# Two attention layers: chunked relative-bias, then forgetting attention, with gated projections

A Trainium2 kernel in Tile, and a series of changes to it. Each change is traced through the code, then its result is given.

The kernel runs two layers over 256 rows in 16 groups of two heads, and every large matmul uses operands split into a high and a low F32R part, three products each. `Feed` streams weight blocks on the SP queue into `raw`, ACT and VectorE split them into `hi` and `lo`, and `Unit.step` accumulates them in two PSUM banks. Attention for a group is a generator (`side_a` or `side_b`) of 11 stages, and `drive` and `project` run those stages between the matmul blocks of later units. Tiles of pool `att` have one slot per tag, and 16 slots of pool `big` hold the transposed activations and the attention outputs `oA` and `oB`. Semaphores come from tracked reads and writes; the first layer is scheduled automatically, and from the second layer's loop on `tc.manual_schedule()` keeps code order.

## The reference

~~~python
import jax, jax.numpy as jnp
from jax import lax
import numpy as np
D_MODEL = 2048
BATCH = 1
SEQ = 256
DEPTH = 2
CHUNK = 64
EXPAND = 2
D_INNER = EXPAND * D_MODEL
HEAD_DIM = 128
N_HEADS = D_INNER // HEAD_DIM
N_LEFT_CHUNKS = 8
BAND = (N_LEFT_CHUNKS + 1) * CHUNK
REL_CLIP = 256
N_REL = 2 * REL_CLIP + 1
Q_BLOCK = 128
N_A_LAYERS = DEPTH // 2
N_B_LAYERS = DEPTH - N_A_LAYERS
EPS = 1e-6
NEG_INF = -1e30
kernel_name = "yoco_chunked_relbias_forgetting_attn"
def rms_norm(x, g):
    xf = x.astype(jnp.float32)
    y = xf * lax.rsqrt(jnp.mean(xf * xf, axis=-1, keepdims=True) + EPS)
    return (y * g.astype(jnp.float32)).astype(x.dtype)
def split_heads(t):
    return t.reshape(t.shape[0], t.shape[1], N_HEADS, HEAD_DIM)
def chunked_relbias_attention(q, k, v, rel_bias):
    b, s = q.shape[0], q.shape[1]
    n_chunks = s // CHUNK
    pad = N_LEFT_CHUNKS * CHUNK
    k_pad = jnp.pad(k, ((0, 0), (pad, 0), (0, 0), (0, 0)))
    v_pad = jnp.pad(v, ((0, 0), (pad, 0), (0, 0), (0, 0)))
    qi = jnp.arange(CHUNK)[:, None]
    kj = jnp.arange(BAND)[None, :]
    rel_idx = jnp.clip(pad + qi - kj, -REL_CLIP, REL_CLIP) + REL_CLIP
    bias = rel_bias.astype(jnp.float32)[:, rel_idx]
    scale = HEAD_DIM ** -0.5
    band_pos = jnp.arange(BAND)
    def one_chunk(c):
        start = c * CHUNK
        q_c = lax.dynamic_slice_in_dim(q, start, CHUNK, axis=1)
        k_c = lax.dynamic_slice_in_dim(k_pad, start, BAND, axis=1)
        v_c = lax.dynamic_slice_in_dim(v_pad, start, BAND, axis=1)
        sc = jnp.einsum('bqhd,bkhd->bhqk', q_c, k_c).astype(jnp.float32) * scale + bias
        valid = (start + band_pos) >= pad
        sc = jnp.where(valid[None, None, None, :], sc, NEG_INF)
        p = jax.nn.softmax(sc, axis=-1).astype(v.dtype)
        return jnp.einsum('bhqk,bkhd->bqhd', p, v_c)
    out = lax.map(one_chunk, jnp.arange(n_chunks))
    return jnp.moveaxis(out, 0, 1).reshape(b, s, N_HEADS, HEAD_DIM)
def forgetting_attention(q, k, v, cum_logf_h):
    s = q.shape[1]
    scale = HEAD_DIM ** -0.5
    outs = []
    for i in range(s // Q_BLOCK):
        q0 = i * Q_BLOCK
        end = q0 + Q_BLOCK
        q_b = q[:, q0:end]
        k_b = k[:, :end]
        v_b = v[:, :end]
        sc = jnp.einsum('bqhd,bkhd->bhqk', q_b, k_b).astype(jnp.float32) * scale
        decay = cum_logf_h[:, :, q0:end, None] - cum_logf_h[:, :, None, :end]
        causal = (q0 + jnp.arange(Q_BLOCK))[:, None] >= jnp.arange(end)[None, :]
        sc = jnp.where(causal[None, None], sc + decay, NEG_INF)
        p = jax.nn.softmax(sc, axis=-1).astype(v.dtype)
        outs.append(jnp.einsum('bhqk,bkhd->bqhd', p, v_b))
    return jnp.concatenate(outs, axis=1)
def setup_inputs(seed: int = 0) -> dict:
    key = jax.random.key(seed)
    ks = jax.random.split(key, 16)
    f32 = jnp.float32
    d_scale = D_MODEL ** -0.5
    out_scale = 0.5 * D_INNER ** -0.5
    x = jax.random.normal(ks[0], (BATCH, SEQ, D_MODEL), f32)
    a_norm = 1.0 + 0.02 * jax.random.normal(ks[1], (N_A_LAYERS, D_MODEL), f32)
    a_w_in = d_scale * jax.random.normal(ks[2], (N_A_LAYERS, D_MODEL, 4 * D_INNER), f32)
    a_rel_bias = 0.1 * jax.random.normal(ks[3], (N_A_LAYERS, N_HEADS, N_REL), f32)
    a_w_out = out_scale * jax.random.normal(ks[4], (N_A_LAYERS, D_INNER, D_MODEL), f32)
    kv_norm = 1.0 + 0.02 * jax.random.normal(ks[5], (D_MODEL,), f32)
    kv_w = d_scale * jax.random.normal(ks[6], (D_MODEL, 2 * D_INNER), f32)
    f_w = d_scale * jax.random.normal(ks[7], (D_MODEL, N_HEADS), f32)
    f_b = jnp.linspace(1.0, 5.0, N_HEADS, dtype=f32) + 0.1 * jax.random.normal(ks[8], (N_HEADS,), f32)
    b_norm = 1.0 + 0.02 * jax.random.normal(ks[9], (N_B_LAYERS, D_MODEL), f32)
    b_w_in = d_scale * jax.random.normal(ks[10], (N_B_LAYERS, D_MODEL, 2 * D_INNER), f32)
    b_w_out = out_scale * jax.random.normal(ks[11], (N_B_LAYERS, D_INNER, D_MODEL), f32)
    final_norm = 1.0 + 0.02 * jax.random.normal(ks[12], (D_MODEL,), f32)
    return {"x": x, "a_norm": a_norm, "a_w_in": a_w_in, "a_rel_bias": a_rel_bias,
            "a_w_out": a_w_out, "kv_norm": kv_norm, "kv_w": kv_w, "f_w": f_w,
            "f_b": f_b, "b_norm": b_norm, "b_w_in": b_w_in, "b_w_out": b_w_out,
            "final_norm": final_norm}
def reference(x, a_norm, a_w_in, a_rel_bias, a_w_out, kv_norm, kv_w, f_w, f_b,
              b_norm, b_w_in, b_w_out, final_norm):
    b, s, _ = x.shape
    k_sh = v_sh = cum_logf_h = None
    for layer in range(DEPTH):
        if layer < N_A_LAYERS:
            h = rms_norm(x, a_norm[layer])
            q, k, v, g = jnp.split(h @ a_w_in[layer], 4, axis=-1)
            o = chunked_relbias_attention(split_heads(q), split_heads(k), split_heads(v),
                                          a_rel_bias[layer]).reshape(b, s, D_INNER)
            x = x + (o * jax.nn.silu(g)) @ a_w_out[layer]
        else:
            if layer == N_A_LAYERS:
                h_kv = rms_norm(x, kv_norm)
                k_s, v_s = jnp.split(h_kv @ kv_w, 2, axis=-1)
                k_sh, v_sh = split_heads(k_s), split_heads(v_s)
                logf = jax.nn.log_sigmoid((h_kv @ f_w + f_b).astype(jnp.float32))
                cum_logf_h = jnp.transpose(jnp.cumsum(logf, axis=1), (0, 2, 1))
            lb = layer - N_A_LAYERS
            h = rms_norm(x, b_norm[lb])
            q, g = jnp.split(h @ b_w_in[lb], 2, axis=-1)
            o = forgetting_attention(split_heads(q), k_sh, v_sh, cum_logf_h).reshape(b, s, D_INNER)
            x = x + (o * jax.nn.silu(g)) @ b_w_out[lb]
    return rms_norm(x, final_norm)
_drawn_inputs = setup_inputs
def setup_inputs(seed=0):
    import zlib
    import numpy as np
    out = dict(_drawn_inputs(seed))
    spreads = {}
    factors = {'a_norm': 8.0,
     'a_rel_bias': 8.0,
     'kv_norm': 8.0,
     'f_w': 2.932,
     'b_norm': 8.0,
     'final_norm': 2.903}
    for name, (base, spread) in spreads.items():
        noise = np.random.default_rng([zlib.crc32(name.encode()), seed]).standard_normal(out[name].shape)
        drawn = base * np.exp(spread * noise) if base else spread * noise
        out[name] = __import__('jax').numpy.asarray(drawn.astype(out[name].dtype))
    for name, factor in factors.items():
        out[name] = (out[name] * factor).astype(out[name].dtype)
    return out
~~~

## The kernel

This version passes the check below.

~~~python
import numpy as np
from contextlib import ExitStack
import concourse.bass as bass
import concourse.tile as tile
from concourse import mybir
from concourse.masks import make_identity
from concourse._compat import with_exitstack
F32 = mybir.dt.float32
F32R = mybir.dt.float32r
BF16 = mybir.dt.bfloat16
AF = mybir.ActivationFunctionType
OP = mybir.AluOpType
AX = mybir.AxisListType
P = 128
S = 256
NT = S // P
D = 2048
DI = 4096
H = 32
DH = 128
CHUNK = 64
REL = 256
NREL = 2 * REL + 1
EPS = 1e-6
NEG = -1e30
SCALE = DH ** -0.5
KD = D // P
KI = DI // P
HG = 2
NG = H // HG
GC = HG * DH
UN = 512
KB = 2
IL = 2
HN = UN // IL
SQ = 32
NQ = P // SQ
RAW = 3
SPLIT = 4
DEPTH = 3
LATE = 8
SUM_STEPS = (7, 8)
EXTRA = 2
WOVEN = [(0, 0), (1, 0)] + [(0, b) for b in range(1, 8)]
KEPT = 5
BIG = 8
TERMS = 8
HEAT = 9
WAIT = 8
A_SECOND = {0: 2, 6: 1, 7: 2}
A_FIRST = {1: 2}
A_NEXT = {0: 1, 2: 99}
B_FIRST = {0: 1, 3: 1, 5: 1, 6: 2}
B_SECOND = {0: 1, 1: 1}
B_NEXT = {0: 1, 1: 99}
FORGET_STEPS = {0: 1, 2: 1, 6: 1, 7: 1}
def r32(ap):
    return ap.bitcast(F32)
def cols(v, j):
    return v[:, :, j].rearrange("p a n -> p n a")
@with_exitstack
def trunk(ctx, tc, x, x_t, gains, a_w_in, a_rel, a_w_out, kv_w, f_w, f_b, b_w_in, b_w_out, final_norm, out):
    nc = tc.nc
    pe, act, dve, pool, sp = nc.tensor, nc.scalar, nc.vector, nc.gpsimd, nc.sync
    const = ctx.enter_context(tc.tile_pool(name="const", bufs=1))
    big = ctx.enter_context(tc.tile_pool(name="big", bufs=16))
    stream = ctx.enter_context(tc.tile_pool(name="stream", bufs=3))
    att = ctx.enter_context(tc.tile_pool(name="att", bufs=1))
    small = ctx.enter_context(tc.tile_pool(name="small", bufs=2))
    ps_acc = ctx.enter_context(tc.tile_pool(name="ps_acc", bufs=4, space=bass.MemoryType.PSUM))
    ps_at = ctx.enter_context(tc.tile_pool(name="ps_at", bufs=4, space=bass.MemoryType.PSUM))
    dram = ctx.enter_context(tc.tile_pool(name="dram", bufs=1, space=bass.MemoryType.DRAM))
    def bank(name):
        return ps_at.tile([P, 512], F32, name=name, tag="at")
    def big_tile(shape, dt, name):
        return big.tile(shape, dt, name=name, tag="big")
    xf = x.rearrange("b (t p) d -> p (b t) d", p=P)
    of = out.rearrange("b (t p) d -> p (b t) d", p=P)
    ident = const.tile([P, P], F32, name="ident")
    make_identity(nc, ident)
    gain = const.tile([P, 3 * KD], F32, name="gain")
    act.dma_start(out=gain, in_=gains)
    def heat(n):
        z = const.tile([P, P + UN], BF16, name="zeros")
        dve.memset(z, 0.0)
        ps = bank("heat")
        for i in range(n):
            pe.matmul(ps, z[:, :P], z[:, P:], start=i == 0, stop=i == n - 1)
    heat(HEAT)
    GA, GKV, GB = 0, KD, 2 * KD
    power = const.tile([P, NT], F32, name="power")
    pool.memset(power, -0.5)
    ones = const.tile([P, 1], F32, name="ones")
    pool.memset(ones, 1.0)
    def rstd_of(ssq, name):
        v = small.tile([P, NT], F32, name=f"v_{name}", tag="rs_v")
        dve.tensor_scalar(v, ssq, 1.0 / D, EPS, op0=OP.mult, op1=OP.add)
        r = const.tile([P, NT], F32, name=f"rstd_{name}")
        pool.tensor_tensor(r, v, power, op=OP.pow)
        hr = const.tile([P, NT], F32, name=f"half_{name}")
        pool.tensor_scalar(hr, r, 0.5, None, op0=OP.mult)
        return r, hr
    class Stat:
        def __init__(self, name, n):
            self.hi = [big_tile([P, BIG, S], F32R, name=f"{name}h{i}") for i in range(n // BIG)]
            self.lo = [big_tile([P, BIG, S], F32R, name=f"{name}l{i}") for i in range(n // BIG)]
        def h(self, k):
            return self.hi[k // BIG][:, k % BIG, :]
        def l(self, k):
            return self.lo[k // BIG][:, k % BIG, :]
    def advance(side, n=1):
        if side is not None:
            for _ in range(n):
                next(side, None)
    def finish(side):
        advance(side, 99)
    def split_x1(src, k, like=lambda v: v):
        hi, lo = like(x1T.h(k)), like(x1T.l(k))
        act.activation(hi, src, AF.Copy)
        dve.tensor_sub(lo, src, r32(hi))
    def split_x(dst, src_ps, k, g0, by_dve=False):
        hi, lo = dst.h(k), dst.l(k)
        gk = gain[:, g0 + k:g0 + k + 1]
        if by_dve:
            dve.tensor_scalar(hi, src_ps, gk, None, op0=OP.mult)
        else:
            act.activation(hi, src_ps, AF.Copy, scale=gk)
        dve.scalar_tensor_tensor(lo, src_ps, gk, r32(hi), op0=OP.mult, op1=OP.subtract)
    def x_to_T(src, k0):
        banks = []
        for c in range(0, 4, 2):
            ps = bank(f"xT_{k0 + c}")
            for i in range(2):
                for t in range(NT):
                    pe.transpose(ps[:, i * S + t * P:i * S + (t + 1) * P],
                                 src[t][:, (c + i) * P:(c + i + 1) * P], ident)
            banks.append(ps)
        for c in range(4):
            split_x1(banks[c // 2][:, c % 2 * S:(c % 2 + 1) * S], k0 + c)
            yield
    def mm3(acc, lhs, k, ts, hi, lo, nk, begun):
        parts = [(lhs.h(k), hi), (lhs.h(k), lo), (lhs.l(k), hi)]
        steps = [(t, i) for t in ts for i in range(3)]
        if k < KB:
            steps = [(t, i) for i in (0, 2, 1) for t in ts]
        for t, i in steps:
            x, w = parts[i]
            pe.matmul(acc[t], x[:, t * P:(t + 1) * P], w,
                      start=t not in begun, stop=k == nk - 1 and i == 2)
            begun.add(t)
    class Feed:
        def __init__(self, todo):
            self.todo = iter(todo)
            self.ready, self.loaded = [], []
            self.also, self.early = {}, []
        def load(self, spec, b, first):
            if self.early:
                raw = self.early.pop(0)
            else:
                raw = stream.tile([P, IL, KB, HN], F32, name=f"{spec['name']}_raw{b}", tag="raw", bufs=RAW)
            for j in range(KB) if first else [slice(None)]:
                if first:
                    first(j)
                sp.dma_start(out=raw[:, :, j], in_=spec["w"][b][:, :, j])
            return raw
        def begin(self, first=None):
            spec, b = next(self.todo, (None, 0))
            if spec:
                load, *splits = self.also.get((spec["name"], b), (None, None, None))
                if load:
                    load()
                self.loaded.append((spec, b, self.load(spec, b, first), splits))
        def prepare(self, ahead=True, parts=(slice(None),)):
            if not self.loaded:
                self.begin()
            if not self.loaded:
                return
            spec, b, raw, (before, behind) = self.loaded.pop(0)
            if before:
                before()
            nm, h = spec["name"], b - (spec["nk"] // KB - spec["late"])
            if 0 <= h < spec["kept"]:
                both = big_tile([P, 2, IL, KB, HN], F32R, f"{nm}_keep{b}")
                hi, lo = both[:, 0], both[:, 1]
            else:
                hi = stream.tile([P, IL, KB, HN], F32R, name=f"{nm}_hi{b}", tag="hi", bufs=SPLIT)
                lo = stream.tile([P, IL, KB, HN], F32R, name=f"{nm}_lo{b}", tag="lo", bufs=SPLIT)
            if spec["g0"] is not None:
                for j in range(KB):
                    gk = gain[:, spec["g0"] + b * KB + j:][:, :1]
                    act.activation(hi[:, :, j], raw[:, :, j], AF.Copy, scale=gk)
                    dve.scalar_tensor_tensor(lo[:, :, j], raw[:, :, j], gk, r32(hi[:, :, j]),
                                             op0=OP.mult, op1=OP.subtract)
                parts = ()
            for j in parts:
                act.activation(hi[:, :, j], raw[:, :, j], AF.Copy)
                dve.tensor_sub(lo[:, :, j], raw[:, :, j], r32(hi[:, :, j]))
            if behind:
                behind()
            self.ready.append((hi, lo))
            if ahead:
                self.refill()
        def refill(self):
            while len(self.loaded) < RAW:
                n = len(self.loaded)
                self.begin()
                if len(self.loaded) == n:
                    break
        def fill(self):
            while len(self.ready) <= DEPTH:
                n = len(self.ready)
                self.prepare()
                if len(self.ready) == n:
                    break
        def get(self):
            self.fill()
            return self.ready.pop(0)
    def spec(name, w, nk, late=0, kept=0, g0=None):
        return dict(name=name, w=w, nk=nk, late=late, kept=kept, g0=g0)
    def whole(spec):
        return [(spec, b) for b in range(spec["nk"] // KB)]
    qkvg = []
    for g in range(NG):
        qkvg.append(spec(f"aqk{g}", a_w_in[2 * g], KD))
        qkvg.append(spec(f"avg{g}", a_w_in[2 * g + 1], KD))
    woven = [(qkvg[u], b) for u, b in WOVEN]
    todo = woven + [i for i in whole(qkvg[1]) if i not in woven]
    for sp_ in qkvg[2:]:
        todo += whole(sp_)
    ao = [spec(f"ao{u}", a_w_out[u], KI) for u in range(4)]
    for sp_ in ao:
        todo += whole(sp_)
    for g in range(NG):
        qkvg.append(spec(f"bqg{g}", b_w_in[g], KD, g0=GB))
        qkvg.append(spec(f"bkv{g}", kv_w[g], KD, g0=GKV))
    bo = [spec(f"bo{u}", b_w_out[u], KI, LATE if u == 3 else 0, KEPT if u == 3 else 0) for u in range(4)]
    for sp_ in qkvg[2 * NG:]:
        todo += whole(sp_)
    ao_order = [i for sp_ in ao for i in whole(sp_)]
    bo_order = [i for sp_ in bo for i in whole(sp_)]
    bo_order.insert(KI // KB + WAIT, bo_order.pop(KI // KB - 1))
    todo += bo_order
    feed = Feed(todo)
    order = iter(qkvg)
    class Unit:
        def __init__(self, lhs, sp_):
            self.lhs, self.nk, self.late = lhs, sp_["nk"], sp_["late"]
            self.acc = [ps_acc.tile([P, UN], F32, name=f"{sp_['name']}_acc{t}", tag="acc") for t in range(NT)]
            self.held, self.left, self.begun = [], self.nk // KB, set()
        def step(self, b):
            hi, lo = feed.get()
            hold = b >= self.nk // KB - self.late
            if hold:
                self.held.append((b, hi, lo))
            for j in range(KB):
                mm3(self.acc, self.lhs, b * KB + j, range(1 if hold else NT), cols(hi, j), cols(lo, j), self.nk,
                    self.begun)
            self.left -= 1
            if not self.left:
                for b, hi, lo in self.held:
                    for j in range(KB):
                        mm3(self.acc, self.lhs, b * KB + j, [1], cols(hi, j), cols(lo, j), self.nk, self.begun)
    def unit(lhs):
        yield from rest(Unit(lhs, next(order)))
    def rest(u):
        for b in range(u.nk // KB - u.left, u.nk // KB):
            u.step(b)
            yield u.acc
    def project(lhs, order, begun, closed, sides):
        units = {}
        for sp_, b in order:
            u = int(sp_["name"][-1])
            if u not in units:
                units[u] = Unit(lhs, sp_)
            units[u].step(b)
            begun(u, b)
            for side, steps in sides:
                if steps:
                    steps[0] -= 1
                    while steps and steps[0] <= 0:
                        next(side, None)
                        steps.pop(0)
            if not units[u].left:
                more = closed(u, units[u].acc)
                if more:
                    sides.append(more)
        for side, _ in sides:
            finish(side)
    def turn(src, n, name, queues=(pool,) * NQ, home=None):
        y, z = home or [att.tile([P, NQ, n, SQ], F32, name=name + i, tag=i) for i in "YZ"]
        dve.transpose(y, src.rearrange("p n (j u) -> p j n u", u=SQ))
        for i in range(NQ):
            for j in range(NQ):
                queues[j].dma_start(out=r32(z)[j * SQ:(j + 1) * SQ, i],
                                    in_=y[i * SQ:(i + 1) * SQ, j])
        return r32(z)
    def evac_scaled(acc, c0, c1, rs, dst):
        for t in range(NT):
            act.activation(dst[:, t], acc[t][:, c0:c1], AF.Copy, scale=rs[:, t:t + 1])
    def split_pairs(many):
        out = []
        for srcs, tag in many:
            nt = srcs[0].shape[1]
            out.append([att.tile([P, len(srcs), nt * P], F32R, name=f"{tag}{x}", tag=f"{tag}{x}") for x in "hl"])
        for k in range(len(many[0][0])):
            for (srcs, _), (hi, lo) in zip(many, out):
                h, l = (v[:, k].rearrange("p (t i u) -> p t i u", t=srcs[k].shape[1], u=SQ) for v in (hi, lo))
                act.activation(h, srcs[k], AF.Copy)
                dve.tensor_sub(l, srcs[k], r32(h))
        return out
    def split(srcs, tag):
        return split_pairs([(srcs, tag)])[0]
    def dot3(out_, a, b, start=True, stop=True):
        pe.matmul(out_, a[0], b[0], start=start, stop=False)
        pe.matmul(out_, a[0], b[1], start=False, stop=False)
        pe.matmul(out_, a[1], b[0], start=False, stop=stop)
    def attention(g, biases, qk, vg, half, ocat, queues=(pool,) * NQ, home=None):
        z = turn(qk.rearrange("p t (c d) -> p (t c) d", d=DH), NT * 2 * HG, "qk", queues, home)
        qkT = z.rearrange("p i (t c) u -> p c t i u", t=NT)
        yield
        bias1, bias0 = biases()
        yield
        (kh, kl), (qh, ql) = split_pairs([([qkT[:, HG + i] for i in range(HG)], "wide"),
                                          ([qkT[:, i, 1:] for i in range(HG)], "q1")])
        q0 = att.tile([P, HG, P], F32, name="q0", tag="oT")
        act.activation(q0.rearrange("p h (i u) -> p h i u", u=SQ),
                       qkT[:, :HG, 0], AF.Copy)
        yield
        s1p = bank("s1p")[:, :].rearrange("p (i s) -> p i s", i=HG)
        s0p = bank("s0p")[:, :HG * P].rearrange("p (i s) -> p i s", i=HG)
        for i in range(HG):
            dot3(s1p[:, i], (qh[:, i], ql[:, i]), (kh[:, i], kl[:, i]))
        for i in range(HG):
            pe.matmul(s0p[:, i], q0[:, i], qkT[:, HG + i, 0], start=True, stop=True)
        NB = 1 + NT
        sg = att.tile([P, HG * NB + NT * HG, P], F32, name="sg", tag="R")
        sv = sg[:, :HG * NB].rearrange("p (i c) k -> p i (c k)", i=HG)
        nm = small.tile([P, NT, HG], F32, name="nm")
        sm = small.tile([P, NT, HG], F32, name="sm")
        for t, sp_, s_, bias in ((1, s1p, sv[:, :, P:], bias1), (0, s0p, sv[:, :, :P], bias0)):
            dve.scalar_tensor_tensor(s_, sp_, SCALE, bias, op0=OP.mult, op1=OP.add)
            dve.tensor_reduce(nm[:, t], s_, axis=AX.X, op=OP.max, negate=True)
            for i in range(HG):
                act.activation(s_[:, i], s_[:, i], AF.Exp, bias=nm[:, t, i:i + 1],
                               accum_out=sm[:, t, i:i + 1])
            if t:
                yield
        yield
        c = small.tile([P, NT, HG], F32, name="csc")
        dve.reciprocal(c, sm)
        dve.tensor_mul(c, c, half[:, :, None].to_broadcast([P, NT, HG]))
        (vh, vl, v1), gs = vg()
        for t in range(NT):
            for i in range(HG):
                act.activation(sg[:, HG * NB + t * HG + i], gs[:, t, i * DH:(i + 1) * DH], AF.Copy,
                               scale=c[:, t, i:i + 1])
        yield
        z = turn(sg, HG * NB + NT * HG, "sg")
        pT = z[:, :, :HG * NB].rearrange("p i (h c) u -> p h c i u", h=HG)
        gT = z[:, :, HG * NB:].rearrange("p i (t h) u -> p h t i u", t=NT)
        yield
        ph, pl = split([pT[:, i, :NT] for i in range(HG)], "wide")
        yield
        op = bank("op").rearrange("p (i s) -> p i s", i=HG)
        for i in range(HG):
            cols = slice(i * DH, (i + 1) * DH)
            dot3(op[:, i], (vh[:, cols], vl[:, cols]), (ph[:, i], pl[:, i]), i == 0, False)
        for i in range(HG):
            pe.matmul(op[:, i, P:], v1[:, i * DH:(i + 1) * DH], pT[:, i, NT], start=False, stop=i == HG - 1)
        yield
        oT = att.tile([P, HG, S], F32, name="oT", tag="oT")
        for i in range(HG):
            dve.tensor_mul(*(v[:, i].rearrange("p (t i u) -> p t i u", t=NT, u=SQ) for v in (oT, op)), gT[:, i])
        h0 = g * HG
        hi = ocat.hi[h0 // BIG][:, h0 % BIG:h0 % BIG + HG, :]
        lo = ocat.lo[h0 // BIG][:, h0 % BIG:h0 % BIG + HG, :]
        act.activation(hi, oT, AF.Copy)
        dve.tensor_sub(lo, oT, r32(hi))
        yield
    def v_split(acc, c0, rs):
        hi = att.tile([P, GC], F32R, name="vh")
        lo = att.tile([P, GC], F32R, name="vl")
        v1 = att.tile([P, GC], F32, name="v1")
        src = acc[0][:, c0:c0 + GC]
        act.activation(hi, src, AF.Copy, scale=rs[:, 0:1])
        dve.scalar_tensor_tensor(lo, src, rs[:, 0:1], r32(hi), op0=OP.mult, op1=OP.subtract)
        act.activation(v1, acc[1][:, c0:c0 + GC], AF.Copy, scale=rs[:, 1:2])
        return hi, lo, v1
    def rows(n, name):
        return att.tile([P, NT, n], F32, name=name, tag="R")
    def gate_from(acc, c0, half):
        gs = att.tile([P, NT, GC], F32, name="gs")
        for t in range(NT):
            th = gs[:, t]
            act.activation(th, acc[t][:, c0:c0 + GC], AF.Tanh, scale=half[:, t:t + 1])
            dve.scalar_tensor_tensor(gs[:, t], th, 1.0, acc[t][:, c0:c0 + GC], op0=OP.add, op1=OP.mult)
        return gs
    first = [big_tile([P, 2, IL, KB, HN], F32, name=f"first{i}") for i in range(2)]
    feed.early += [first[i][:, j] for i in range(2) for j in range(2)]
    sq = [big_tile([P, BIG, S], F32, name="sq0"), first[1].rearrange("p r a j n -> p (r a j) n")]
    turned = big_tile([P, 2, NQ, 2 * HG * NT, SQ], F32, name="turned")
    home = [turned[:, i] for i in range(2)]
    xT = Stat("xT", KD)
    xr, homes = {}, iter(["wideh", "tb", "widel", "oT", "gs", "R", "Y", "Z", "wideh"])
    def load_xT(k0, k1):
        xr[k0] = att.tile([P, k1 - k0, S], F32, name=f"xr{k0}", tag=next(homes))
        sp.dma_start(out=xr[k0], in_=x_t[:, k0:k1])
    def split_xT(k0, k1, by_dve=False):
        for k in range(k0, k1):
            split_x(xT, xr[k0][:, k - k0], k, GA, by_dve=by_dve)
    def square(k0, k1):
        act.activation(sq[k0 // BIG][:, k0 % BIG:k0 % BIG + k1 - k0], xr[k0], AF.Square)
    def norm_a():
        for v in sq:
            for k in (0, 4):
                dve.tensor_add(v[:, k:k + 2], v[:, k:k + 2], v[:, k + 2:k + 4])
            dve.tensor_add(v[:, :2], v[:, :2], v[:, 4:6])
            dve.tensor_add(v[:, 0], v[:, 0], v[:, 1])
            yield
        ps = bank("ssq")
        for t in range(NT):
            for i in (1, 0):
                pe.matmul(ps[:, t:t + 1], sq[i][:, 0, t * P:(t + 1) * P], ones, start=i == 1, stop=i == 0)
        rs.extend(rstd_of(ps[:, :NT], "a"))
        yield
    def halves():
        for j in range(KB):
            split_xT(j, j + 1, not j)
            yield j
    for i in range(1, KD // KB):
        feed.also[qkvg[0]["name"], i] = (lambda k=i * KB: load_xT(k, k + KB),
                                         lambda k=i * KB: split_xT(k, k + KB),
                                         lambda k=i * KB: square(k, k + KB))
    feed.also[qkvg[0]["name"], 0] = (None, None, lambda: [square(j, j + 1) for j in range(KB)])
    load_xT(0, 1)
    feed.begin(lambda j: load_xT(1, 2) if j else None)
    feed.prepare(False, halves())
    for i in range(2 * EXTRA - 1):
        feed.begin(None if i else lambda j: None)
        feed.prepare(False, range(KB))
    for _ in range(RAW):
        feed.begin()
    oA = Stat("oA", KI)
    def side_a(g, accs):
        tb = att.tile([P, HG, S], F32, name="tb", tag="tb")
        for lo_, hi_, c0 in ((0, CHUNK, CHUNK), (CHUNK, P, 0)):
            sp.dma_start(out=tb[lo_:hi_, :, c0:], in_=bass.AP(
                tensor=a_rel.tensor, offset=a_rel.offset + g * HG * NREL + REL + 1 - P + lo_ + c0,
                ap=[[1, hi_ - lo_], [NREL, HG], [1, S - c0]]))
        def biases():
            pool.memset(tb[:CHUNK, :, :CHUNK], NEG)
            return tb[:, :, ::-1], tb[:, :, P - 1::-1]
        qk = rows(UN, "qk")
        evac_scaled(accs["qk"], 0, UN, rsA, qk)
        yield
        def vg():
            return accs["v"], accs["g"]
        yield from attention(g, biases, qk, vg, halfA, oA, (pool, pool, pool, act), home)
    def close_vg(accs):
        accs["v"] = v_split(accs["vg"], 0, rsA)
        accs["g"] = gate_from(accs["vg"], GC, halfA)
    def drive(gen, side, steps, hooks={}, old=None, old_steps={}):
        acc = None
        for i, acc in enumerate(gen):
            advance(old, old_steps.get(i, 0))
            advance(side, steps.get(i, 0))
            if i in hooks:
                hooks[i]()
        return acc
    def woven_units():
        us = [Unit(xT, next(order)) for _ in range(2)]
        norm = norm_a()
        for i, (u, b) in enumerate(WOVEN):
            us[u].step(b)
            if i in SUM_STEPS:
                next(norm)
        finish(norm)
        return us
    rs, prev = [], None
    for g in range(NG):
        if g == 1:
            pass
        accs = {}
        if g:
            accs["qk"] = drive(unit(xT), prev, A_FIRST)
            vg = unit(xT)
        else:
            first, second = woven_units()
            rsA, halfA = rs
            accs["qk"], vg = first.acc, rest(second)
        old, prev = prev, side_a(g, accs)
        advance(prev)
        accs["vg"] = drive(vg, prev, A_SECOND, {}, old, A_NEXT)
        close_vg(accs)
    x1d = dram.tile([P, NT, D], F32, name="x1d")
    ssq1 = const.tile([P, NT, 4], F32, name="ssq1")
    x1T = Stat("x1T", KD)
    def x1_to_T(xin, u):
        z = turn(xin.rearrange("p t (c d) -> p (t c) d", d=P), NT * 4, "xin")
        xinT = z.rearrange("p i (t c) u -> p c t i u", t=NT)
        yield
        for i in range(4):
            for t in range(NT):
                split_x1(xinT[:, i, t], u * 4 + i,
                         lambda v: v[:, t * P:(t + 1) * P].rearrange("p (i u) -> p i u", u=SQ))
            yield
    xins = {}
    def load_xin(src, u):
        xins[u] = att.tile([P, NT, UN], F32, name="xin", tag="R")
        sp.dma_start(out=xins[u], in_=src[:, :, u * UN:(u + 1) * UN])
    last = []
    fw = big_tile([P, KD, H], F32, name="fw")
    fwp = big_tile([P, KD, 2, H], F32R, name="fwp")
    fb = const.tile([P, H], F32, name="fb")
    def load_forget():
        sp.dma_start(out=fw, in_=f_w.rearrange("(k p) h -> p k h", p=P))
        sp.dma_start(out=fb, in_=bass.AP(tensor=f_b.tensor, offset=f_b.offset, ap=[[0, P], [1, H]]))
    def split_forget():
        dve.tensor_mul(fw, fw, gain[:, GKV:GKV + KD][:, :, None].to_broadcast([P, KD, H]))
        act.activation(fwp[:, :, 0], fw, AF.Copy)
        dve.tensor_sub(fwp[:, :, 1], fw, r32(fwp[:, :, 0]))
    def ao_begun(u, b):
        if b == 11:
            load_xin(xf, u)
        if u == 3 and b == 2:
            load_forget()
        if u == 3 and b == 7:
            split_forget()
    def ao_closed(u, acc):
        cs, xin = slice(u * UN, (u + 1) * UN), xins.pop(u)
        for t in range(NT):
            dve.tensor_add(xin[:, t], acc[t], xin[:, t])
            sp.dma_start(out=x1d[:, t, cs], in_=xin[:, t])
        more = x1_to_T(xin, u) if u < 3 else x_to_T([xin[:, t] for t in range(NT)], u * 4)
        if u < 3:
            next(more)
        for t in range(NT):
            act.activation(att.tile([P, UN], F32, name="junk", tag="tb"), xin[:, t], AF.Square,
                           accum_out=ssq1[:, t, u:u + 1])
        if u < 3:
            return more, [8, 1, 1, 1]
        last.append(more)
    project(oA, ao_order, ao_begun, ao_closed, [(prev, [1, 1, 7, 2, 1])])
    tot1 = const.tile([P, NT], F32, name="tot1")
    dve.tensor_reduce(tot1, ssq1, axis=AX.X, op=OP.add)
    rsB, halfB = rstd_of(tot1, "b")
    cum = const.tile([P, NT, H], F32, name="cum")
    cumd = dram.tile([H, S], F32, name="cumd")
    def forget():
        zp = bank("zp")[:2 * H, :S]
        for k in range(KD):
            both = fwp[:, k].rearrange("p a h -> p (a h)")
            pe.matmul(zp, both, x1T.h(k), start=k == 0, stop=False)
            pe.matmul(zp, both, x1T.l(k), start=False, stop=k == KD - 1)
        cTs = const.tile([2 * H, S], F32, name="cTs")
        act.activation(cTs, zp, AF.Copy)
        zT = cTs[:H]
        yield
        ps = bank("fps")
        for t in range(NT):
            pe.transpose(ps[:, t * 2 * H:(t + 1) * 2 * H], cTs[:, t * P:(t + 1) * P], ident[:2 * H, :2 * H])
        n = NT * H
        wt = att.tile([P, 6, n], F32, name="f_work", tag="tb")
        w = {nm: wt[:, i] for i, nm in enumerate(("z", "a", "e", "s", "s2", "q"))}
        w["l"] = const.tile([P, n], F32, name="f_l")
        parts = ps[:, :2 * n].rearrange("p (t a h) -> p a t h", t=NT, h=H)
        high = w["a"].rearrange("p (t h) -> p t h", t=NT)
        dve.tensor_copy(high, parts[:, 0])
        dve.tensor_add(high, high, parts[:, 1])
        for t in range(NT):
            dve.scalar_tensor_tensor(w["z"][:, t * H:(t + 1) * H], w["a"][:, t * H:(t + 1) * H],
                                     rsB[:, t:t + 1], fb, op0=OP.mult, op1=OP.add)
        dve.scalar_tensor_tensor(w["a"], w["z"], -1.0, w["z"], op0=OP.mult, op1=OP.max)
        act.activation(w["e"], w["a"], AF.Exp, scale=-1.0)
        dve.tensor_scalar(w["s2"], w["e"], 2.0, None, op0=OP.add)
        dve.reciprocal(w["s"], w["s2"])
        dve.tensor_mul(w["s"], w["s"], w["e"])
        dve.tensor_mul(w["s2"], w["s"], w["s"])
        dve.tensor_scalar(w["q"], w["s2"], 1.0 / (2 * TERMS + 1), None, op0=OP.mult)
        for i in range(TERMS - 1, 0, -1):
            dve.scalar_tensor_tensor(w["q"], w["q"], 1.0 / (2 * i + 1), w["s2"], op0=OP.add, op1=OP.mult)
        dve.scalar_tensor_tensor(w["q"], w["q"], 1.0, w["s"], op0=OP.add, op1=OP.mult)
        dve.tensor_scalar(w["a"], w["z"], 0.0, None, op0=OP.min)
        dve.scalar_tensor_tensor(w["l"], w["q"], -2.0, w["a"], op0=OP.mult, op1=OP.add)
        yield
        triu = att.tile([P, P], F32, name="triu", tag="vh")
        pool.memset(triu, 1.0)
        pool.affine_select(out=triu, in_=triu, compare_op=OP.is_ge, fill=0.0, base=0,
                           pattern=[[1, P]], channel_multiplier=-1)
        full = att.tile([P, P], F32, name="full", tag="vl")
        pool.memset(full, 1.0)
        cp = bank("cp")
        for t in range(NT):
            for c in range(t + 1):
                pe.matmul(cp[:, t * H:(t + 1) * H], triu if c == t else full, w["l"][:, c * H:(c + 1) * H],
                          start=c == 0, stop=c == t)
        dve.tensor_copy(cum, cp[:, :n].rearrange("p (t h) -> p t h", t=NT))
        yield
        cT = bank("cT")
        for t in range(NT):
            pe.transpose(cT[:H, t * P:(t + 1) * P], cum[:, t], ident)
        dve.tensor_copy(zT, cT[:H, :S])
        sp.dma_start(out=cumd, in_=zT)
        yield
    oB = Stat("oB", KI)
    def side_b(g, accs):
        cb = att.tile([P, HG, S], F32, name="cb", tag="tb")
        sp.dma_start(out=cb, in_=bass.AP(tensor=cumd.tensor, offset=cumd.offset + g * HG * S,
                                           ap=[[0, P], [S, HG], [1, S]]))
        def biases():
            d0 = att.tile([P, HG, P], F32, name="d0")
            for i in range(HG):
                h = g * HG + i
                act.activation(d0[:, i], cb[:, i, :P], AF.Identity, bias=cum[:, 0, h:h + 1], scale=-1.0)
                act.activation(cb[:, i], cb[:, i], AF.Identity, bias=cum[:, 1, h:h + 1], scale=-1.0)
            for ap in (cb[:, :, P:], d0):
                pool.affine_select(out=ap, in_=ap, compare_op=OP.is_ge, fill=NEG, base=0,
                                   pattern=[[0, HG], [-1, P]], channel_multiplier=1)
            return cb, d0
        qk, gs = accs["q"]
        kv = accs["kv"]
        evac_scaled(kv, 0, GC, rsB, qk[:, :, GC:])
        rest_of = attention(g, biases, qk, lambda: (v, gs), halfB, oB, home=home)
        yield
        next(rest_of)
        yield
        v = v_split(kv, GC, rsB)
        next(rest_of)
        yield
        yield from rest_of
    def open_b(accs):
        qk, qg = rows(UN, "qk"), accs["qg"]
        evac_scaled(qg, 0, GC, rsB, qk[:, :, :GC])
        accs["q"] = qk, gate_from(qg, GC, halfB)
    old = prev = None
    fg = forget()
    ctx.enter_context(tc.manual_schedule())
    for g in range(NG):
        accs = {}
        accs["qg"] = drive(unit(x1T), prev if g else last[0], B_FIRST if g else {0: 99}, {}, old, B_NEXT)
        accs["kv"] = drive(unit(x1T), prev if g else fg, B_SECOND if g else FORGET_STEPS, {2: lambda: open_b(accs)})
        old, prev = prev, side_b(g, accs)
        advance(prev)
    gfin = big_tile([P, D], F32, name="gfin")
    ssq2 = const.tile([P, NT, 4], F32, name="ssq2")
    xg = [big_tile([P, D], F32, name=f"xg{t}") for t in range(NT)]
    def residual(acc, xin, u, t):
        cs = slice(u * UN, (u + 1) * UN)
        dve.tensor_add(xin[:, t], acc[t], xin[:, t])
        act.activation(att.tile([P, UN], F32, name="junk", tag="tb"), xin[:, t], AF.Square,
                       accum_out=ssq2[:, t, u:u + 1])
        dve.scalar_tensor_tensor(xg[t][:, cs], xin[:, t], -0.5, gfin[:, cs], op0=OP.mult, op1=OP.mult)
    part = const.tile([P, NT], F32, name="part")
    def norm_head():
        dve.tensor_reduce(part, ssq2[:, :, :3], axis=AX.X, op=OP.add)
        dve.tensor_scalar(part, part, 1.0 / D, EPS, op0=OP.mult, op1=OP.add)
    def finish_tile(t):
        w = small.tile([P, 5], F32, name=f"fin{t}", tag="fin")
        v, sd, y, e, r = (w[:, i:i + 1] for i in range(5))
        dve.tensor_scalar(v, ssq2[:, t, 3:4], 1.0 / D, part[:, t:t + 1], op0=OP.mult, op1=OP.add)
        act.activation(sd, ssq2[:, t, 3:4], AF.Sqrt, bias=part[:, t:t + 1], scale=1.0 / D)
        dve.reciprocal(y, sd)
        dve.scalar_tensor_tensor(e, y, v, y, op0=OP.mult, op1=OP.mult)
        dve.scalar_tensor_tensor(r, e, -3.0, y, op0=OP.add, op1=OP.mult)
        for u in range(4):
            cs = slice(u * UN, (u + 1) * UN)
            if u % 2:
                act.activation(xg[t][:, cs], xg[t][:, cs], AF.Copy, scale=r)
            else:
                dve.tensor_scalar(xg[t][:, cs], xg[t][:, cs], r, None, op0=OP.mult)
            (act if u % 2 else sp).dma_start(out=of[:, t, cs], in_=xg[t][:, cs])
    def bo_begun(u, b):
        if (u, b) == (0, 4):
            sp.dma_start(out=gfin, in_=bass.AP(tensor=final_norm.tensor, offset=final_norm.offset,
                                               ap=[[0, P], [1, D]]))
        if b == (11 if u else 14):
            load_xin(x1d, u)
    def bo_closed(u, acc):
        xin = xins.pop(u)
        for t in range(NT):
            residual(acc, xin, u, t)
            if u == 2 and t == 1:
                norm_head()
            if u == 3:
                finish_tile(t)
    project(oB, bo_order, bo_begun, bo_closed, [(old, [1, 1, 0]), (prev, [1, 3, 2, 1, 0, 2, 0, 7, 2, 1])])
_INS = ["x", "x_t", "gains", "a_w_in", "a_rel_bias", "a_w_out", "kv_w", "f_w", "f_b", "b_w_in", "b_w_out",
        "final_norm"]
def _units(w, starts):
    k = w.shape[0] // P
    out = []
    for parts in starts:
        n = UN // len(parts)
        cols = np.concatenate([w[:, c:c + n] for c in parts], axis=1)
        out.append(cols.reshape(k // KB, KB, P, HN, IL).transpose(0, 2, 4, 1, 3))
    return np.ascontiguousarray(np.stack(out))
def kernel(**inputs):
    import concourse.bacc as bacc
    from concourse.bass_utils import run_bass_kernel_spmd
    given = {n: np.asarray(a) for n, a in inputs.items()}
    for name in ("a_norm", "a_w_in", "a_rel_bias", "a_w_out", "b_norm", "b_w_in", "b_w_out"):
        given[name] = given[name].reshape(given[name].shape[1:])
    norms = np.stack([given[n].reshape(KD, P) for n in ("a_norm", "kv_norm", "b_norm")])
    given["gains"] = norms.transpose(2, 0, 1).reshape(P, 3 * KD)
    given["x_t"] = given["x"].reshape(S, KD, P).transpose(2, 1, 0)
    pairs = [[i * DI + g * GC, (i + 1) * DI + g * GC] for g in range(NG) for i in (0, 2)]
    given["a_w_in"] = _units(given["a_w_in"], pairs)
    for name in ("kv_w", "b_w_in"):
        given[name] = _units(given[name], pairs[::2])
    for name in ("a_w_out", "b_w_out"):
        given[name] = _units(given[name], [[u * UN] for u in range(4)])
    nc = bacc.Bacc("TRN2", target_bir_lowering=False, num_devices=1)
    arrays, args = {}, []
    for name in _INS:
        a = np.ascontiguousarray(given[name])
        arrays[f"in_{name}"] = a
        args.append(nc.dram_tensor(f"in_{name}", a.shape, mybir.dt.from_np(a.dtype), kind="ExternalInput").ap())
    o = nc.dram_tensor("out_0", (1, S, D), F32, kind="ExternalOutput").ap()
    with tile.TileContext(nc) as tc:
        trunk(tc, *args, o)
    r = run_bass_kernel_spmd(nc, [arrays], core_ids=[0])
    return r.results[0]["out_0"]
~~~

## The check

Each version is built for the chip and then run in the instruction-level simulator with its race detector on. The run must end, and the outputs must be finite and agree with the reference within bounds. A version can fail by a data race (a PSUM bank conflict among them), a semaphore race, a deadlock, NaN or inf, wrong values, a read of memory that it has not written, or a refusal by the build. The simulator fills memory that was never written with NaN and refuses most reads of bytes that still belong to an earlier tile. Tile gives a tile its slot at its first write; tiles of one tag take their slots in the order in which the code first writes them, while other ready work may be reordered; a deadlock over slots is found when the kernel is built.

## Change 1, to the kernel above

~~~diff
--- before.py
+++ after.py
@@ -479,7 +479,7 @@
     rs, prev = [], None
     for g in range(NG):
         if g == 1:
-            pass
+            ctx.enter_context(tc.manual_schedule())
         accs = {}
         if g:
             accs["qk"] = drive(unit(xT), prev, A_FIRST)
@@ -518,7 +518,7 @@
     def split_forget():
         dve.tensor_mul(fw, fw, gain[:, GKV:GKV + KD][:, :, None].to_broadcast([P, KD, H]))
         act.activation(fwp[:, :, 0], fw, AF.Copy)
-        dve.tensor_sub(fwp[:, :, 1], fw, r32(fwp[:, :, 0]))
+        dve.tensor_sub(fwp[:, :, 1], fw, fwp[:, :, 0])
     def ao_begun(u, b):
         if b == 11:
             load_xin(xf, u)
@@ -540,7 +540,7 @@
         if u < 3:
             return more, [8, 1, 1, 1]
         last.append(more)
-    project(oA, ao_order, ao_begun, ao_closed, [(prev, [1, 1, 7, 2, 1])])
+    project(oA, ao_order, ao_begun, ao_closed, [(prev, [2, 0, 7, 2, 1])])
     tot1 = const.tile([P, NT], F32, name="tot1")
     dve.tensor_reduce(tot1, ssq1, axis=AX.X, op=OP.add)
     rsB, halfB = rstd_of(tot1, "b")
@@ -634,7 +634,6 @@
         accs["q"] = qk, gate_from(qg, GC, halfB)
     old = prev = None
     fg = forget()
-    ctx.enter_context(tc.manual_schedule())
     for g in range(NG):
         accs = {}
         accs["qg"] = drive(unit(x1T), prev if g else last[0], B_FIRST if g else {0: 99}, {}, old, B_NEXT)
@@ -683,7 +682,7 @@
                 norm_head()
             if u == 3:
                 finish_tile(t)
-    project(oB, bo_order, bo_begun, bo_closed, [(old, [1, 1, 0]), (prev, [1, 3, 2, 1, 0, 2, 0, 7, 2, 1])])
+    project(oB, bo_order, bo_begun, bo_closed, [(old, [1, 1, 0]), (prev, [1, 3, 2, 1, 1, 1, 0, 7, 2, 1])])
 _INS = ["x", "x_t", "gains", "a_w_in", "a_rel_bias", "a_w_out", "kv_w", "f_w", "f_b", "b_w_in", "b_w_out",
         "final_norm"]
 def _units(w, starts):
~~~

The change enters `tc.manual_schedule()` at `g == 1` of the first layer's loop, drops `r32` from one operand in `split_forget`, and shifts two step lists of `prev`. Two things are to be checked: whether every first write into an `att` or `big` slot from there on follows, in code order, the last read of the slot's previous tile, and whether `dve.tensor_sub` may read `fwp[:, :, 0]` as F32R beside `fw`.

`rest(second)` of group 0 starts with one block done by `WOVEN`, so it yields 7 times and the entry `7: 2` of `A_SECOND` is never reached. Of the 11 stages of `side_a`, group 0 brings 4 into `g == 1`; `A_FIRST` adds stages 5 and 6, which write the scores into `sg`, tag "R", one slot. Then `advance(prev)` starts group 1, whose `evac_scaled` first-writes `qk`, also tag "R". Stages 7 and 8 of group 0, the gate copies into `sg` and `turn(sg, ...)`, come later, through `A_NEXT`.

In code order the ACT copy into `qk` waits for the slot of `sg`. That slot is freed by the `dve.transpose` of `sg`, which waits for the ACT gate copies, and these stand behind the `qk` copy on ACT. The circle is closed. With three blocks already split (`DEPTH`) and three more loaded (`RAW`), behind the same copy stand the splits that free the three `raw` tiles of `avg1` (blocks 3, 4, 5), so the load of block 6 stops too.

In `split_forget`, `r32` only relabels the same four-byte values, so the subtraction is no fault. The build deadlocks over "R".

Verdict: it deadlocks.

Result: the version deadlocked.

~~~text
DeadlockException: Deadlock detected!
Tile qk_738 (needed by I-739, InstActivation from kernel.py::299) is waiting for a slot of tag 'R' of pool 'att' (bufs=1); all of that tag's slots are held by sg_616.
Tile avg1_raw6_747 (needed by I-748, InstDMACopy from kernel.py::164) is waiting for a slot of tag 'raw' of pool 'stream' (bufs=3); all of that tag's slots are held by avg1_raw3_685, avg1_raw4_703, avg1_raw5_721.
If the tiles on a line above must be live at the same time, raise bufs= for their tag or give some of them another tag.
  line 718, in kernel: with tile.TileContext(nc) as tc:
~~~

## Change 2, to the kernel above

~~~diff
--- before.py
+++ after.py
@@ -479,7 +479,7 @@
     rs, prev = [], None
     for g in range(NG):
         if g == 1:
-            pass
+            ctx.enter_context(tc.manual_schedule())
         accs = {}
         if g:
             accs["qk"] = drive(unit(xT), prev, A_FIRST)
@@ -509,8 +509,9 @@
         xins[u] = att.tile([P, NT, UN], F32, name="xin", tag="R")
         sp.dma_start(out=xins[u], in_=src[:, :, u * UN:(u + 1) * UN])
     last = []
-    fw = big_tile([P, KD, H], F32, name="fw")
-    fwp = big_tile([P, KD, 2, H], F32R, name="fwp")
+    forgets = big_tile([P, 3, KD, H], F32, name="forgets")
+    fw, fwp = forgets[:, 0], forgets[:, 1:].rearrange("p a k h -> p (a k h)").rearrange(
+        "p (k a h) -> p k a h", a=2, h=H)
     fb = const.tile([P, H], F32, name="fb")
     def load_forget():
         sp.dma_start(out=fw, in_=f_w.rearrange("(k p) h -> p k h", p=P))
@@ -518,7 +519,7 @@
     def split_forget():
         dve.tensor_mul(fw, fw, gain[:, GKV:GKV + KD][:, :, None].to_broadcast([P, KD, H]))
         act.activation(fwp[:, :, 0], fw, AF.Copy)
-        dve.tensor_sub(fwp[:, :, 1], fw, r32(fwp[:, :, 0]))
+        dve.tensor_sub(fwp[:, :, 1], fw, fwp[:, :, 0])
     def ao_begun(u, b):
         if b == 11:
             load_xin(xf, u)
@@ -540,7 +541,7 @@
         if u < 3:
             return more, [8, 1, 1, 1]
         last.append(more)
-    project(oA, ao_order, ao_begun, ao_closed, [(prev, [1, 1, 7, 2, 1])])
+    project(oA, ao_order, ao_begun, ao_closed, [(prev, [2, 0, 7, 2, 1])])
     tot1 = const.tile([P, NT], F32, name="tot1")
     dve.tensor_reduce(tot1, ssq1, axis=AX.X, op=OP.add)
     rsB, halfB = rstd_of(tot1, "b")
@@ -634,7 +635,6 @@
         accs["q"] = qk, gate_from(qg, GC, halfB)
     old = prev = None
     fg = forget()
-    ctx.enter_context(tc.manual_schedule())
     for g in range(NG):
         accs = {}
         accs["qg"] = drive(unit(x1T), prev if g else last[0], B_FIRST if g else {0: 99}, {}, old, B_NEXT)
@@ -683,7 +683,7 @@
                 norm_head()
             if u == 3:
                 finish_tile(t)
-    project(oB, bo_order, bo_begun, bo_closed, [(old, [1, 1, 0]), (prev, [1, 3, 2, 1, 0, 2, 0, 7, 2, 1])])
+    project(oB, bo_order, bo_begun, bo_closed, [(old, [1, 1, 0]), (prev, [1, 3, 2, 1, 1, 1, 0, 7, 2, 1])])
 _INS = ["x", "x_t", "gains", "a_w_in", "a_rel_bias", "a_w_out", "kv_w", "f_w", "f_b", "b_w_in", "b_w_out",
         "final_norm"]
 def _units(w, starts):
~~~

The change packs `fw` and `fwp` into one F32 tile `forgets`, drops an `r32`, enters `tc.manual_schedule()` at `g == 1`, and shifts two step lists. Two things are to be checked: whether the matmuls in `forget` may take the F32 operand `both` with the F32R operands `x1T.h(k)` and `x1T.l(k)`, and whether code order from `g == 1` on frees each slot before its next first write.

`forgets` is declared F32, and `fwp` is a slice of it under two `rearrange` calls with no bitcast, so `both = fwp[:, k].rearrange("p a h -> p (a h)")` is 64 columns of F32. `x1T` is a `Stat`, whose tiles are declared F32R. `pe.matmul(zp, both, x1T.h(k), ...)` therefore pairs an F32 stationary operand with an F32R moving one. The build takes a matmul with such an input only when both sides carry one dtype; `dot3` pairs F32R with F32R, and `q0` meets `qkT` as F32. The call is refused at k = 0 in the first stage of `forget`, which `FORGET_STEPS` runs at i = 0 of the second layer's `kv` drive.

From `g == 1` on code order holds a second fault. Group 1's `qk` is first-written on ACT while group 0's `sg` holds the one "R" slot, and the gate copies that `turn(sg, ...)` needs stand behind that write on ACT. Slots are scheduled only on leaving `with tile.TileContext(nc) as tc:`, while the matmul call is checked as `trunk` runs, so the dtype refusal is met first.

Verdict: the build refuses it.

Result: the version was refused by the build.

~~~text
AssertionError: matmul: lhsT has dtype dt.float32 and rhs dt.float32r; when either input is float32 or float32r both must have the same dtype (the compiler back end fails NEFF generation with NCC_IBIR034 "Mixing of 32-bit and non-32-bit Matmult inputs not supported"); tensor_copy one operand into a tile of the other's dtype
  line 641, in trunk: accs["kv"] = drive(unit(x1T), prev if g else fg, B_SECOND if g else FORGET_STEPS, {2: lambda: open_b(accs)})
  line 466, in drive: advance(side, steps.get(i, 0))
  line 114, in advance: next(side, None)
  line 554, in forget: pe.matmul(zp, both, x1T.h(k), start=k == 0, stop=False)
~~~

## Change 3, to the kernel above

~~~diff
--- before.py
+++ after.py
@@ -634,7 +634,6 @@
         accs["q"] = qk, gate_from(qg, GC, halfB)
     old = prev = None
     fg = forget()
-    ctx.enter_context(tc.manual_schedule())
     for g in range(NG):
         accs = {}
         accs["qg"] = drive(unit(x1T), prev if g else last[0], B_FIRST if g else {0: 99}, {}, old, B_NEXT)
@@ -683,7 +682,7 @@
                 norm_head()
             if u == 3:
                 finish_tile(t)
-    project(oB, bo_order, bo_begun, bo_closed, [(old, [1, 1, 0]), (prev, [1, 3, 2, 1, 0, 2, 0, 7, 2, 1])])
+    project(oB, bo_order, bo_begun, bo_closed, [(old, [1, 1, 0]), (prev, [1, 3, 2, 1, 1, 1, 0, 7, 2, 1])])
 _INS = ["x", "x_t", "gains", "a_w_in", "a_rel_bias", "a_w_out", "kv_w", "f_w", "f_b", "b_w_in", "b_w_out",
         "final_norm"]
 def _units(w, starts):
~~~

The change removes `tc.manual_schedule()` ahead of the second layer's loop and runs one stage of `prev` a block later in the last projection. Two things are to be checked: whether the automatic order can give every single-slot `att` tag to its next tile without a cycle of waits, and whether each `cb` load through the hand-built access pattern on `cumd` still waits for the store in `forget`.

For each group `open_b` first-writes `qk`, tag "R", at i = 2 of the second drive. Stage 2 of `side_b` turns it at i = 0 of the next drive, `sg` takes the slot at i = 6, and stage 8 turns `sg` at i = 1 of the second drive, one block ahead of the next `qk`. `cb` is last read at stage 5, `gs` at 7, `vh` and `vl` at 10, `Y` at 8 and `Z` at 11, each ahead of its tag's next tile; the other tags keep the base's code order, which runs without a deadlock. In the last projection stage 6 now follows block 8; `sg` is turned after block 9, `load_xin` needs "R" at block 15, and stage 11 (block 19) precedes the read of heads 30 and 31 at block 25. First writes of a tag keep code order, so the earliest unissued instruction never waits on a later one, and no cycle forms.

`forget` stores `cumd` in its fourth stage, at i = 7 of group 0's second drive. Every `cb` load is traced after that, names `cumd.tensor`, and reads 512 of its 8192 elements. The tracked write-then-read pair makes each load wait for the store.

Verdict: it passes the check.

Result: the version passed the check.

## Change 4, to the kernel above

~~~diff
--- before.py
+++ after.py
@@ -540,7 +540,7 @@
         if u < 3:
             return more, [8, 1, 1, 1]
         last.append(more)
-    project(oA, ao_order, ao_begun, ao_closed, [(prev, [1, 1, 7, 2, 1])])
+    project(oA, ao_order, ao_begun, ao_closed, [(prev, [2, 0, 7, 2, 1])])
     tot1 = const.tile([P, NT], F32, name="tot1")
     dve.tensor_reduce(tot1, ssq1, axis=AX.X, op=OP.add)
     rsB, halfB = rstd_of(tot1, "b")
@@ -634,7 +634,6 @@
         accs["q"] = qk, gate_from(qg, GC, halfB)
     old = prev = None
     fg = forget()
-    ctx.enter_context(tc.manual_schedule())
     for g in range(NG):
         accs = {}
         accs["qg"] = drive(unit(x1T), prev if g else last[0], B_FIRST if g else {0: 99}, {}, old, B_NEXT)
~~~

The change makes `prev` run its first two remaining stages together after the second block of the first output projection, and removes `tc.manual_schedule()` ahead of the second layer. Two things are to be checked: whether `sg` is turned before `load_xin` needs its `R` slot and `oA` is complete before its last heads are read, and whether automatic scheduling of the second layer finds a slot order free of deadlock.

`side_a` of group 15 enters `project` with 6 of 11 stages done: one by `advance(prev)`, then 2, 1 and 2 by `A_SECOND`. The list `[2, 0, 7, 2, 1]` has five entries for the five left: stages 7 and 8 run after block 2, then 9, 10 and 11 after blocks 9, 11 and 12. Stage 8 turns `sg`; `load_xin` wants the "R" slot at `b == 11`, block 12, ten blocks later. Stage 11 writes heads 30 and 31 into `oA`, and `b = 15`, block 16, is their first reader. Group 14 was finished inside group 15's drives by `2: 99` of `A_NEXT`.

In the second layer `qk` is turned at stage 2, before stage 5 writes `sg` into "R", and stage 8 (i = 1) turns `sg` before `open_b` (i = 2) writes the next `qk`. `cb` is done at stage 5, `gs` at 7, `vh` and `vl` at 10, `Y` at 8 and `Z` at 11, each ahead of its successor in code; the other tags keep the base's code order, which runs without a deadlock. With first writes of a tag kept in that order, the earliest unissued instruction never waits on a later one, so automatic scheduling meets no circle.

Verdict: it passes the check.

Result: the version passed the check.

## Change 5, to the kernel above

~~~diff
--- before.py
+++ after.py
@@ -518,7 +518,7 @@
     def split_forget():
         dve.tensor_mul(fw, fw, gain[:, GKV:GKV + KD][:, :, None].to_broadcast([P, KD, H]))
         act.activation(fwp[:, :, 0], fw, AF.Copy)
-        dve.tensor_sub(fwp[:, :, 1], fw, r32(fwp[:, :, 0]))
+        dve.tensor_sub(fwp[:, :, 1], fw, fwp[:, :, 0])
     def ao_begun(u, b):
         if b == 11:
             load_xin(xf, u)
@@ -634,7 +634,6 @@
         accs["q"] = qk, gate_from(qg, GC, halfB)
     old = prev = None
     fg = forget()
-    ctx.enter_context(tc.manual_schedule())
     for g in range(NG):
         accs = {}
         accs["qg"] = drive(unit(x1T), prev if g else last[0], B_FIRST if g else {0: 99}, {}, old, B_NEXT)
~~~

The change drops the `r32` bitcast from the last operand of the subtraction in `split_forget` and removes `tc.manual_schedule()` ahead of the second layer's loop. Two things are to be checked: whether `dve.tensor_sub` accepts `fwp[:, :, 0]` as F32R beside the F32 `fw` and yields the same remainder, and whether the scheduler can order the second layer over the single-slot `att` tags without a deadlock.

`act.activation(fwp[:, :, 0], fw, AF.Copy)` stores F32R values, and `r32` is `ap.bitcast(F32)`: it changes the label of the four bytes, not the bytes. The stored number is already in F32R form, so read under either label it is the same. The Trainium skill's VectorE page has the engine compute in FP32, and the same `dve.tensor_sub` already writes an F32R output from an F32 input. The operand names the same region, so its wait on the ACT write stays. `fwp` remains an F32R tile, which matches `x1T` in the matmuls of `forget`.

Without the manual order, slots in the second layer follow the order of first writes. On "R", stage 2 reads `qk` out before stage 5 writes `sg`, and stage 8 at i = 1 reads `sg` out before `open_b` at i = 2 writes the next `qk`. On "tb", `f_work` is done within the second stage of `forget`, and each `cb` at stage 5, before the next `cb`. `gs`, `vh`, `vl`, `Y` and `Z` end at stages 7, 10, 10, 8 and 11, ahead of their successors; the other tags keep the base's code order, which runs without a deadlock. Every holder's last read precedes the next first write in code, so no wait points forward and no deadlock arises.

Verdict: it passes the check.

Result: the version passed the check.

## Change 6, on top of change 3

~~~diff
--- before.py
+++ after.py
@@ -641,6 +641,7 @@
         old, prev = prev, side_b(g, accs)
         advance(prev)
     gfin = big_tile([P, D], F32, name="gfin")
+    sp.dma_start(out=gfin, in_=bass.AP(tensor=final_norm.tensor, offset=final_norm.offset, ap=[[0, P], [1, D]]))
     ssq2 = const.tile([P, NT, 4], F32, name="ssq2")
     xg = [big_tile([P, D], F32, name=f"xg{t}") for t in range(NT)]
     def residual(acc, xin, u, t):
@@ -669,9 +670,6 @@
                 dve.tensor_scalar(xg[t][:, cs], xg[t][:, cs], r, None, op0=OP.mult)
             (act if u % 2 else sp).dma_start(out=of[:, t, cs], in_=xg[t][:, cs])
     def bo_begun(u, b):
-        if (u, b) == (0, 4):
-            sp.dma_start(out=gfin, in_=bass.AP(tensor=final_norm.tensor, offset=final_norm.offset,
-                                               ap=[[0, P], [1, D]]))
         if b == (11 if u else 14):
             load_xin(x1d, u)
     def bo_closed(u, acc):
@@ -682,7 +680,7 @@
                 norm_head()
             if u == 3:
                 finish_tile(t)
-    project(oB, bo_order, bo_begun, bo_closed, [(old, [1, 1, 0]), (prev, [1, 3, 2, 1, 1, 1, 0, 7, 2, 1])])
+    project(oB, bo_order, bo_begun, bo_closed, [(old, [1, 1, 0]), (prev, [4, 2, 1, 1, 1, 7, 2, 1])])
 _INS = ["x", "x_t", "gains", "a_w_in", "a_rel_bias", "a_w_out", "kv_w", "f_w", "f_b", "b_w_in", "b_w_out",
         "final_norm"]
 def _units(w, starts):
~~~

The change issues the `gfin` load before the last projection instead of inside `bo_begun`, and replaces the ten-entry step list of `prev` with an eight-entry one. Two things are to be checked: whether `gfin` gets a `big` slot at its earlier first write without blocking later tiles, and whether `prev` writes its heads into `oB.hi` and `oB.lo` before any `Unit.step` reads them.

Pool `big` has 16 slots. When the second layer's loop ends, `x1T` holds 4, `oB` 8 and `turned` 1, so `gfin` takes a fourteenth at once. The last unit on `x1T` is traced before that load and gives 4 back, and `turned` is last read at stage 5, after block 8. Then `oB`, `gfin`, two `xg` tiles and five kept blocks make 8 + 1 + 2 + 5 = 16. The earlier load blocks nothing.

`side_b` of group 15 enters `project` with 1 of 11 stages done, so ten are left, but the list has eight entries. They run stages 2 to 9 after blocks 4, 6, 7, 8, 9, 16, 18 and 19. Stages 10 and 11 are left to `finish(side)`, after block 64. `load_xin` at block 15 is now traced ahead of stage 8, which frees "R" at block 18; without the manual order ready work may pass it, so it waits and no deadlock forms. Stage 11 alone writes heads 30 and 31, which are `oB.hi[3][:, 6:8]` and its low counterpart. `bo0` at `b = 15`, placed at block 25 by `bo_order.insert`, reads k = 30 and 31 with no write traced ahead of it. Group 12 took that slot for `oB.hi[3]`, yet these bytes still belong to the slot's earlier tile, and the simulator refuses the read; a chip would sum stale values.

Verdict: it reads memory that it has not written, or goes out of bounds.

Result: the version read memory that it had not written, or went out of bounds.

~~~text
RuntimeError: Attempt to read data for sbuf tensor oBh3_8091 (id: 1361) accessed memory that's potentially conflicting with
  - oAh2_177 (line 76, id: 39)
~~~
